# A change to a kernel

A Trainium2 kernel in raw Bass. Each change is traced through the code before it is run; then its result is given, and at the end why.

## The inputs

From the reference program:

~~~python
D_MODEL = 1024
BATCH = 1
SEQ = 256
DEPTH = 2
N_MIXERS = 2
SSM_EXPAND = 2
SSM_D_INNER = SSM_EXPAND * D_MODEL
SSM_HEADDIM = 64
SSM_N_HEADS = SSM_D_INNER // SSM_HEADDIM
SSM_N_GROUPS = 8
SSM_HEADS_PER_GROUP = SSM_N_HEADS // SSM_N_GROUPS
SSM_D_STATE = 128
SSM_CONV_K = 4
SSM_CHUNK = 128
SSM_CONV_DIM = SSM_D_INNER + 2 * SSM_N_GROUPS * SSM_D_STATE
SSM_IN_DIM = SSM_D_INNER + SSM_CONV_DIM + SSM_N_HEADS
ATTN_HEAD_DIM = 64
ATTN_N_HEADS = D_MODEL // (2 * ATTN_HEAD_DIM)
ATTN_V_DIM = 2 * ATTN_HEAD_DIM
ATTN_QKV_DIM = 3 * D_MODEL
ROT_DIM = ATTN_HEAD_DIM // 4
ROPE_THETA = 500000.0
Q_BLOCK = 128
MOE_GROUPS = 4
MOE_EXPERTS_PER_GROUP = 8
MOE_N_EXPERTS = MOE_GROUPS * MOE_EXPERTS_PER_GROUP
MOE_TOP_K = 2
MOE_D_FF = 512
MOE_BLOCK = 128
DEEPNORM_ALPHA = (2 * DEPTH) ** 0.25
DEEPNORM_BETA = (8 * DEPTH) ** -0.25
NORM_EPS = 1e-5
N_SSM_LAYERS = (DEPTH + N_MIXERS - 1) // N_MIXERS
N_ATTN_LAYERS = DEPTH // N_MIXERS
N_META = 16
EXPAND = 2
BLOCK = 128
def setup_inputs(seed=0):
    out = dict(first_inputs(seed))
    for name, value in second_inputs(seed + 1).items():
        if name != "x":
            out[name + "_2"] = value
    return out
def setup_inputs(seed=0):
    import zlib
    import numpy as np
    out = dict(_drawn_inputs(seed))
    spreads = {}
    factors = {'ssm_d': 5.437,
     'ssm_norm_w': 3.256,
     'attn_lam_k2': 3.53,
     'attn_subln_w': 5.825,
     'norm_g_2': 6.636,
     'mla_g_q_lat_2': 8.0,
     'mla_g_kv_lat_2': 8.0,
     'mla_g_qn_2': 8.0,
     'mla_g_kn_2': 8.0,
     'swa_g_qn_2': 8.0,
     'swa_g_kn_2': 8.0,
     'swa_sink_2': 8.0,
     'lru_b_a_2': 64.0,
     'lru_b_x_2': 63.924,
     'lru_conv_b_2': 8.0}
    for name, (base, spread) in spreads.items():
        noise = np.random.default_rng([zlib.crc32(name.encode()), seed]).standard_normal(out[name].shape)
        drawn = base * np.exp(spread * noise) if base else spread * noise
        out[name] = jnp.asarray(drawn.astype(out[name].dtype))
    for name, factor in factors.items():
        out[name] = (out[name] * factor).astype(out[name].dtype)
    return out
~~~

## The kernel

This version passes the check below. Parts that the changes do not touch are left out, as marked.

~~~python
import itertools
import math
from contextlib import ExitStack
import numpy as np
import concourse.bass as bass
from concourse import mybir
ALU = mybir.AluOpType
ACT = mybir.ActivationFunctionType
AXX = mybir.AxisListType.X
F32 = mybir.dt.float32
F32R = mybir.dt.float32r
BF16 = mybir.dt.bfloat16
# ... lines 13 to 20 left out
NE = 32
# ... lines 22 to 43 left out
    def __init__(self, sem, keys, after=None):
        self.sem, self.keys, self.raised, self.after = sem, list(keys), 0, after
# ... lines 46 to 69 left out
        before, self.gone[id(b)], self.at[key] = self.gone.get(id(b)), gone, b
# ... lines 71 to 87 left out
def bc(ap, axis, n):
# ... lines 89 to 91 left out
    return a.broadcast_to(s)
def area(t, at, shape):
    n = int(np.prod(shape))
    ap = t[:, at:at + n]
    if len(shape) == 2:
        ap = ap.rearrange("p (a b) -> p a b", a=shape[0])
    elif len(shape) == 3:
        ap = ap.rearrange("p (a b c) -> p a b c", a=shape[0], b=shape[1])
    elif len(shape) == 4:
        ap = ap.rearrange("p (a b c d) -> p a b c d", a=shape[0], b=shape[1], c=shape[2])
    return ap
class Arena:
    def __init__(self, t, size, at=0):
        self.t, self.size, self.at = t, size, at
    def __call__(self, *shape):
        n = int(np.prod(shape))
        assert self.at + n <= self.size, (self.at, n, self.size)
        a = area(self.t, self.at, shape)
        self.at += n
        return a
def build(nc, A, out):
    ctx = ExitStack()
    with ctx:
# ... lines 115 to 144 left out
        lnb = sb("lnb", [128, 2, 1024])
        with nc.sbuf_tensor("hr", [128, 2, 2, 1024], F32R) as hr:
            pass
        big = sb("big", [128, 16 * 272])
# ... lines 149 to 151 left out
        work = sb("work", [128, 7680])
# ... lines 153 to 172 left out
        consts, late, ln_in, small_in, stored = sem("consts"), sem("late"), sem("ln_in"), sem("small_in"), sem("stored")
# ... lines 174 to 180 left out
        ln_out = Sig(sem("ln_out"), [k + (i,) for k in NORMS for i in range(2)])
# ... lines 182 to 202 left out
        L2, P16 = range(2), range(NE // 2)
        rank_mm, ranked = sig("rank_mm", L2, range(2)), sig("ranked", L2, range(2))
        cnt_mm, flagged = sig("cnt_mm", L2), sig("flagged", L2)
        listed, tabled = sig("listed", L2, (-1, 0, 1) + tuple(range(2, NE // 2, 2))), then(acum_mm, L2)
        high_in, low_in = sig("high_in", L2), sig("low_in", L2)
        slot_mm, swt_in = sig("slot_mm", L2, P16), sig("swt_in", L2, P16)
        yh = Sig(sem("yh"), [(l, p, n) for l, p, n in each(L2, P16, range(2)) if n or p < NE // 2 - 1])
        gat_mm, xg0, xg1 = sig("gat_mm", L2, P16, range(2)), sig("xg0", L2, P16), sig("xg1", L2, P16)
# ... lines 211 to 214 left out
        ys0, ys1, spr_mm = sig("ys0", L2, P16), sig("ys1", L2, P16[:-1]), sig("spr_mm", L2, P16[:-1])
        last_mm = Sig(sem("last_mm"), [(l, n, t) for l, t, n in each(L2, range(2), range(2))])
# ... lines 217 to 319 left out
        MOE_CHUNKS = [(name, p, a) for p in range(NE // 2 - 2) for name in ("mg", "mu", "md") for a in range(2)] + [
            (name, p, a) for names in (("mg", "mu"), ("md",)) for p in (NE // 2 - 2, NE // 2 - 1) for name in names
# ... lines 322 to 344 left out
        ring.add(("lat", 0), 1, lat_mm(1, 0), E)
        ring.add(("lat", 1), 1, lat_mm(1, 1), E)
        ring.add(("eg", 0), 1, eg_mm(3), E)
        ring.add(("uq", 0), 1, pq_mm(1, 1), E)
        ring.add(("ukv",), 1, pk_mm(3, 1), E)
        ring.add(("uq", 1), 1, pq_mm(3, 1), E)
        ring.add(("eg", 1), 1, eg_mm(7), E)
        ring.add(("eg", 2), 1, eg_mm(11), E)
        ring.add(("sq", 0), 1, pq_mm(5, 2), E)
        ring.add(("skv",), 1, pk_mm(4, 2), E)
        ring.add(("eg", 3), 1, eg_mm(15), E)
        ring.add(("sq", 1), 1, pq_mm(7, 2), E)
        ring.add(("eo", 0, 0), 1, eo_mm(0, 0, 2, 0), E)
        for n, k0 in ((0, 8), (1, 0), (1, 8)):
            ring.add(("eo", n, k0), 1, eo_mm(n, k0, 1 if n and k0 else 2, 0), E)
        for cb in range(8):
            if cb == 0 or cb == 4:
                if cb == 0:
                    ring.add(("ow", 0), 1, og_mm(0, 1), E)
                ring.add(("lru", cb // 4), 1, lr_mm(cb + 3, 7), E)
            if cb < 7:
                ring.add(("ow", cb + 1), 1, og_mm(cb + 1, 1), E)
        ring.add(("oo", 0, 0), 1, oo_mm(1, 1, 256), E)
        ring.add(("oo", 0, 1), 1, oo_mm(1, 1, 256), E)
        ring.last(ring.chunks["lru", 1][0])
        ring.add(("oo", 1, 1), 1, oo_mm(1, 1, 256), E)
        ring.add(("oo", 1, 0), 1, oo_mm(1, 1, 256), E)
        ygT = area(big, 0, (16, 256))
        m = Arena(small, 704)
        dt, dtA, acum, nega, expa, dte = m(2, 32), m(2, 32), m(2, 32), m(32), m(2, 32), m(32)
        t1, t2 = m(2, 32), m(2, 32)
        ssq, rsg = m(4), m(4)
        wzdt = area(big, 0, (8, 288))
        def wo(hf, n):
            return kview(8, 512)(ring.view("wo", hf, n))
        def wflat(hf, n):
            return ring.view("wo", hf, n)[:, 0:3584]
        wsumv = ring.view("sum")[:, 0:3584]
        def ya(t, hf):
            return ygT[:, hf:14:2, t * 128:(t + 1) * 128]
        m = Arena(work, 7680)
        acT = m(256)[0:32]
        zs, cv, cs = m(2, 2, 256), m(4, 256), m(2, 4, 256)
        xdt, xD, yv = m(2, 256), m(2, 256), m(2, 256)
        dec = m(2, 4, 128)
        segr = lnb
        ysum = area(work, 2304, (7, 128))
        xde, Bl, S0 = m(256), m(128), m(256)
        m = Arena(small, 704)
        st, mv, rs_ = m(2, 2, 6), m(2, 2), m(2)
        m(2)
        gl, el, mk, rk, pick, tmp = m(2, 8), m(2, 32), m(2, 32), m(2, 32), m(2, 2, 32), m(2, 32)
        wg, oh = pick[:, 0], pick[:, 1]
        mx, mi, s4, mxg, shift = m(2, 8), m(2, 8), m(2, 8), m(2, 8), m(40)
        wres, wtmp = m(2, 32), m(2, 32)
        slot, wsl = m(2, 4), m(2)
        wsum = wtmp.rearrange("p t e -> p (t e)")[:, 0:40]
        m = Arena(work, 7680)
        m(1792)
        token, scaled = m(128).bitcast(BF16), m(128)
        xgT, sg, hs, hT = m(2, 8, 256), m(512), m(512), m(4, 128)
        hT15 = hs.rearrange("p (f s) -> p f s", f=4)
        xR = xgT[:, 1]
        ys = area(big, 0, (1024,))
        mst = small[:, 696:700]
        aside = [big[:, 0:2048], big[:, 2048:4096]]
# ... lines 411 to 417 stand in the diff
        mxs, sums, ss = [m(2, 2), m(2, 2)], [m(2, 2), m(2, 2)], m(4, 2)
        u4 = [m(2, 64) for _ in range(4)]
        m = Arena(work, 7680)
        qs, ks_, vs_ = m(2, 512), m(2, 512), [m(2, 512), m(2, 512)]
        ae = [m(2, 384), m(2, 384)]
        aT, osb = [m(3, 128), m(3, 128)], m(4, 2, 128)
        oT = area(big, 0, (8, 256))
        qT = [area(big, 2048, (4, 256)), area(big, 3072, (4, 256))]
        kT = [area(ring_t[:, NSLOT - 1, :], i * 1024, (4, 256)) for i in range(2)]
        m = Arena(small, 704)
        m(32)
        zss, zrs = m(3, 2), m(4)
        s2 = [m(3, 2), m(3, 2)]
        mxn, sm, esk = [m(3), m(3)], [m(3), m(3)], m(3)
        spl, sp2, sp3 = m(32), m(32), m(32)
# ... lines 433 to 439 stand in the diff
        lat, junk = area(work, m.at, (3, 704)), area(work, m.at + 2112, (384,))
        sqb_q, uq = m(3, 2, 192), m(3, 2, 64)
        es, pt = [m(3, 272), m(3, 272)], [m(3, 272), m(3, 272)]
        RQ, RK = m(3, 2, 64), m(3, 2, 64)
        tail = ring_t[:, NSLOT - 2:NSLOT, :].rearrange("p s n -> p (s n)")
        m = Arena(tail, 8192)
        UQ, UK = m(3, 2, 192), m(3, 2, 192)
        vb = [m(3, 2, 128), m(3, 2, 128)]
        QN, KN = [m(2, 272), m(2, 272)], [m(2, 272), m(2, 272)]
        QR, KR = [m(272), m(272)], [m(272), m(272)]
        QM, KM, VM = m(3, 4, 16), m(3, 4, 16), m(2, 128)
        yT = area(big, 0, (16, 272))
        rt = lnb[:, :, :].rearrange("p a b -> p (a b)")
        squares = [sqb_q, area(rt, 576, (3, 2, 192))]
        cM, sM = area(rt, 0, (3, 32)), area(rt, 96, (3, 32))
        cS, sS = area(rt, 192, (3, 64)), area(rt, 384, (3, 64))
        m = Arena(work, 7680)
        xc, sgt = [m(2, 272), m(2, 272)], [m(2, 272), m(2, 272)]
        rr, tu, hf = [m(2, 2, 272), m(2, 2, 272)], m(2, 2, 272), m(2, 2, 272)
        m = Arena(tail, 8192)
        ii, aa, tt = ([m(2, 2, 272), m(2, 2, 272)] for _ in range(3))
        ysum2 = m(6, 128)
        wsum2 = [lnb[:, :, :].rearrange("p a n -> p (a n)"), area(work, 6528, (1024,))]
        def oo(hf, n):
            return kview(8, 512)(ring.view("oo", hf, n))
        def oflat(hf, n, c0=0, c1=3072):
            return ring.view("oo", hf, n)[:, c0:c1]
        def yo(t, hf):
            return yT[:, hf:12:2, 16 + t * 128:144 + t * 128]
        def flat(x):
            return x.rearrange("p a b c -> p (a b c)")
        gate_b, up_b, th_b, row_b = ps[0], ps[1], ps[1], ps[2:4]
        BEHIND = {2: 1, 4: 2}
        def gat_b(s):
            return (gate_b, up_b) if s in BEHIND else row_b
        macc = [[ps[4], ps[5]], [ps[6], ps[7]]]
        oacc = {"p1": ps[2], "p6": ps[2], "p7": ps[2], "p5": ps[3], "c12": ps[3], "p3": ps[3],
                "p2": ps[7], "c11": ps[7], "c22": ps[5], "c21": ps[7], "p4": ps[7]}
        ab, eb, ob = Banks(ps), Banks(ps), Banks(ps)
        def tensor_warm(e, bank, n):
            for i in range(n):
                e.matmul(bank[:, :], identb, negU.rearrange("p a b -> p (a b)"), start=True, stop=True)
        def tensor_turn(e, s, t, n, bank):
            for k in range(4):
                i = e.transpose(bank[:, k * 128:k * 128 + 128], h[:, t, (4 * n + k) * 128:(4 * n + k + 1) * 128], ident)
            i.then_inc(*turned.up(s, t, n))
        rank_b, count_b = [ps[5]], [ps[4]]
        def tensor_in(e, g, part):
            i = g % 2
            wv = kview(8, 512)(ring.view("w", g))
            wb = kview(8, 512)(ring.view("BC", g // 2))
            half, j = part // 2, part % 2
            if half < 2:
                w0 = kview(8, 128)(ring.view("w", 0)[:, 1024 * j:1024 * j + 1024])
                lw = (wv[:, :, 256 + 128 * j:384 + 128 * j] if g else w0) if half == 0 else \
                    wb[:, :, 256 * j + 128 * i:256 * j + 128 * i + 128]
                if g == 0:
                    for ks in (range(4), range(4, 8)):
                        if half == 0:
                            e.wait_ge(first_in[j], 16)
                            e.wait_ge(x_in[ks[0] // 4], 16)
                        elif j == 0:
                            e.wait_ge(*(ring("BC", 0) if ks[0] else (bc_in, 16)))
                        last = project(e, ps[2 + half][:, j * 256:(j + 1) * 256], lambda k: lw[:, k, :],
                                       lambda k: xS[:, k, :], ks, start=ks[0] == 0, stop=ks[0] == 4)
                else:
# ... lines 506 to 533 left out
        def tensor_scan(e, g, part):
# ... lines 535 to 551 left out
            elif part == 1:
                if g == 0:
# ... lines 554 to 556 left out
                    for t in range(2):
                        b = ps[4 + t]
                        e.matmul(b[:, :], identb, negU.rearrange("p a b -> p (a b)"), start=True, stop=True)
                        for hh in range(4):
                            last = e.matmul(b[:, hh * 128:(hh + 1) * 128],
                                            dtA[:, t, hh:hh + 1].broadcast_to([128, 128]),
# ... lines 563 to 666 left out
        def tensor_gather(e, l, s, parts=(0, 1)):
# ... lines 668 to 672 left out
            for i in parts:
                b = gat_b(s)[i]
                if s == 0:
                    e.wait_ge(*ln_out(f"m{l}", 1, i))
                    tensor_gather_tile(e, 1, i).then_inc(*gat_mm.up(l, 0, i))
# ... lines 678 to 695 left out
                last.then_inc(*gat_mm.up(l, s, i))
# ... lines 697 to 706 left out
        OLD_ROWS = {(NE // 2 - 2, "mu", 0): (0, 0), (NE // 2 - 2, "mu", 1): (0, 1),
                    (NE // 2 - 1, "mg", 0): (1, 0), (NE // 2 - 1, "mg", 1): (1, 1)}
# ... lines 709 to 761 left out
        def tensor_down(e, l, p, ns=(0, 1)):
            e.wait_ge(*hT_in(l, p))
            hx_ = hT15 if p == NE // 2 - 1 else hT
            for n in ns:
# ... lines 766 to 776 left out
                b, s = row_b[n], 1 if p < 2 else 3 if p == 2 else min(p + 2, NE // 2 - 1)
# ... lines 778 to 790 left out
        def tensor_spread(e, l, p, parts=SUMS):
            e.wait_ge(*swt_in(l, p))
            if p == NE // 2 - 1:
# ... lines 794 to 803 left out
            if parts[-1] == (1, 1):
                last.then_inc(*spr_mm.up(l, p))
        def tensor_moe(e, l):
            tensor_gather(e, l, 0)
            for p in P16:
# ... lines 809 to 823 left out
                elif p < NE // 2 - 2:
# ... lines 825 to 829 left out
                elif p == NE // 2 - 2:
# ... lines 831 to 843 left out
            tensor_spread(e, l, NE // 2 - 1)
# ... lines 845 to 862 left out
        def crowded(e, l, body, own, keys, go, v):
            paired, turns = body is sync_crowded, body is tensor_crowded or body is scalar_crowded
            with e.If(v):
# ... lines 866 to 870 left out
                with e.Fori(0, NE // 2 if paired else NE) as i:
# ... lines 872 to 888 left out
        def tensor_crowded(e, l, i, x):
# ... lines 890 to 892 left out
            for t in range(2):
# ... lines 894 to 897 left out
                for f in range(4):
                    last = e.transpose(ps[2][:, f * 128:(f + 1) * 128], hx[:, f * 128:(f + 1) * 128], ident)
                last.then_inc(*xp.up(t, "T"))
                e.wait_ge(*xd(t, "hT"))
                for n in range(2):
                    project(e, macc[t][n][:, :], lambda f: hTx[:, f, :], lambda f: wdv[:, 4 * n + f, :],
                            range(4), start=False, stop=False).then_inc(*xp.up(t, f"d{n}"))
        def scalar_crowded(e, l, i, x):
            xp, xd, xa = Sig(x_pe, X_PE), Sig(x_dve, X_DVE), Sig(x_act, X_ACT)
            for t in range(2):
# ... lines 908 to 910 left out
                e.activation(gx, ps[0][:, :], ACT.Silu).then_inc(*xa.up(t))
        def vector_crowded(e, l, i, x):
            xp, xd, xa = Sig(x_pe, X_PE), Sig(x_dve, X_DVE), Sig(x_act, X_ACT)
            for t in range(2):
                e.wait_ge(*xa(t))
                e.wait_ge(*xp(t, "u"))
                e.tensor_tensor(hx, gx, ps[1][:, :], ALU.mult).then_inc(*xd.up(t, "x"))
                e.wait_ge(*xd(t, "x"))
                e.tensor_scalar(hx, hx, wres[:, t, 0:1], None, ALU.mult).then_inc(*xd.up(t, "h"))
                e.wait_ge(*xp(t, "T"))
                e.tensor_copy(hTx, ps[2][:, :].rearrange("p (f s) -> p f s", f=4)).then_inc(*xd.up(t, "hT"))
# ... lines 922 to 1539 left out
                    last = e.matmul(eb["oo", own][:, 0:w], yT[:, k, 16 + t * 128:144 + t * 128], oo(k % 2, n)[:, k // 2, c:c + w],
                                    start=own == "g" and k == 12, stop=k == ks[-1], skip_group_check=True)
                if ks[-1] == 15:
                    last.then_inc(*oo_mm.up(n, t, c))
        def tensor_odd(e):
            e.wait_ge(*zT_in(1, 0, 1))
            tensor_odd_first(e, "oc", 0, 144)
            tensor_rms(e, 1, 1)
            tensor_odd_first(e, "og", 0, 144)
            eb.give(eb["eo", 1, 1], eo_in(1, 1))
            e.wait_ge(*zT_in(1, 1, 1))
            tensor_odd_first(e, "oc", 144, 272)
            tensor_odd_first(e, "og", 144, 272)
            for cb in range(8):
                tensor_odd_gates(e, cb)
                if cb < 7:
                    tensor_odd_conv(e, cb + 1)
                    tensor_odd_gate(e, cb + 1)
            for name in SEVEN:
                tensor_odd_mix(e, name)
            e.wait_ge(*y_in(6))
            tensor_odd_late(e, (12, 13))
            e.wait_ge(*y_in(7))
            tensor_odd_late(e, (14, 15))
        def tensor(e):
            e.wait_ge(*zeroed("ones"))
            for i in range(14):
                e.matmul(ps[6][:, 0:128], ones[:, :], ones[:, :], start=True, stop=True)
            for part in range(4):
                tensor_in(e, 0, part)
            tensor_first_gate(e)
            e.wait_ge(ident_in, 16)
            for g in range(8):
                for part in range(4):
                    tensor_scan(e, g, part)
                    if g == 7:
                        tensor_mix(e, ("p1", "p5", "p2", "p6")[part])
                    elif part < 3:
                        tensor_in(e, g + 1, 2 * part)
                        if g + part == 0:
                            tensor_decay(e)
                        tensor_in(e, g + 1, 2 * part + 1)
            for name, t, n in (("c11", 0, 0), ("c22", 1, 1), ("c12", 0, 1), ("c21", 1, 0)):
                tensor_last_group(e, name, t, n)
            for name in ("p3", "p7", "p4"):
                tensor_mix(e, name)
            tensor_router(e, 0, (ps[0], ps[2]), (ps[1], ps[4]), ps[6])
            tensor_ranks(e, 0, rank_b[0], count_b[0], ps[6], ps[1])
            tensor_moe(e, 0)
            tensor_attention(e)
            ab.skip(3)
            banks = []
            for what in ("lg0", "lg1", "turn0", "turn1"):
                b, gone = ab.take((what,), routed(1))
                if gone:
                    e.wait_ge(*gone)
                banks.append(b)
            tensor_router(e, 1, banks[0:2], banks[2:4], ab["acc", 0, 0])
            rank_b.append(ab["acc", 0, 1])
            count_b.append(banks[3])
            tensor_ranks(e, 1, rank_b[1], count_b[1], ab["acc", 0, 0])
            tensor_moe(e, 1)
            tensor_even(e)
            tensor_odd(e)
        def scalar_turned(e, s, t, n, bank):
            e.wait_ge(*turned(s, t, n))
# ... lines 1606 to 1612 stand in the diff
                e.wait_ge(*mm_off(g - 2))
            e.activation(cs[:, g % 2], cv, ACT.Silu).then_inc(*cs_in.up(g))
        def scalar_z(e, g):
            e.wait_ge(*mm_z(g))
            if g > 1:
                e.wait_ge(*gated(g - 2))
            e.activation(zs[:, g % 2].rearrange("p t n -> p (t n)"), ps[7][:, :], ACT.Silu).then_inc(*zs_in.up(g))
        def scalar_rows(e, g):
            e.dma_start(segr[:, g % 2, :], acum_rows[4 * g:4 * g + 4].rearrange("h l -> (h l)").unsqueeze(0)
                        .broadcast_to([128, 1024])).then_inc(rows_in[g % 2], 16)
        def scalar_mamba(e):
            e.wait_ge(consts, 48)
            e.activation(nega, R("a_log"), ACT.Exp).then_inc(*nega_e.up(0))
            scalar_cs(e, 0)
            e.wait_ge(*dt_abs(0))
            e.activation(t1, t1, ACT.Exp, scale=-1.0).then_inc(*as_.up())
            e.wait_ge(*as_())
            e.activation(t2, t1, ACT.Ln, bias=1.0).then_inc(*dt_ln.up(0))
            e.wait_ge(*mm_z(0))
            e.activation(zs[:, 0, 0], ps[7][:, 0:256], ACT.Silu).then_inc(*as_.up())
            e.activation(zs[:, 0, 1], ps[5][:, 0:256], ACT.Silu).then_inc(*zs_in.up(0))
            e.wait_ge(*acT_in(0))
            e.dma_start(acum_rows, acT).then_inc(rows_out, 16)
            e.wait_ge(*dte_d(0))
            e.activation(dte, dte, ACT.Exp).then_inc(*as_.up())
            e.activation(expa, acum, ACT.Exp).then_inc(*expa_e.up(0))
            for g in range(8):
                e.wait_ge(*mm_cb(g))
                if g:
                    e.wait_ge(*mm_S(g - 1))
                e.copy(Bl, ps[1][:, 0:128]).then_inc(*Bl_in.up(g))
                for t in range(2):
                    e.wait_ge(*dec_d(g, t))
                    e.activation(dec[:, t], dec[:, t], ACT.Exp).then_inc(*dec_e.up(g, t))
                if g == 0:
                    e.wait_ge(rows_out, 32)
                    scalar_rows(e, 1)
                    scalar_rows(e, 2)
                elif g < 6:
                    scalar_rows(e, g + 2)
                elif g == 7:
                    load_ln(e, 0)
                e.wait_ge(*mm_S(g))
                e.copy(S0, ps[6][:, 0:256]).then_inc(*S0_in.up(g))
                e.wait_ge(*gated(g))
                e.activation(xD[:, 0], yv[:, 0], ACT.Square, accum_out=ssq[:, 0:1]).then_inc(*as_.up())
                e.activation(xD[:, 1], yv[:, 1], ACT.Square, accum_out=ssq[:, 1:2]).then_inc(*y_sq.up(g))
                if g < 7:
                    scalar_cs(e, g + 1)
                    scalar_z(e, g + 1)
                e.wait_ge(*tr_y(g))
                e.activation(ygT[:, 2 * g, :], ps[4][:, 0:256], ACT.Copy, scale=C("norm_w", 2 * g)).then_inc(*as_.up())
                e.activation(ygT[:, 2 * g + 1, :], ps[4][:, 256:512], ACT.Copy,
                             scale=C("norm_w", 2 * g + 1)).then_inc(*ygT_in.up(g))
            e.wait_ge(late, 64)
            e.wait_ge(*mm_off(6))
            e.wait_ge(*cs_in(7))
            e.activation(cv[0:16].rearrange("p a b -> p (a b)"), hm[0:16], ACT.Square, scale=1.0 / 32,
                         accum_out=mst[0:16, 0:1]).then_inc(*z_sq.up(0, 2))
            e.wait_ge(*z_rs(0, 2))
            e.activation(hm[0:16], hm[0:16], ACT.Copy, scale=mst[0:16, 0:1]).then_inc(*mz_in.up(0))
        def scalar_mixed(e, l, turn):
            for t in range(2):
                for n in range(2):
                    scalar_turned(e, f"m{l}", t, n, turn[n])
            if l == 0:
# ... lines 1679 to 1691 left out
        def scalar_gathered(e, l, s):
            e.wait_ge(*gat_mm(l, s, 1))
            e.copy(gathered(s, 1), gat_b(s)[1][:, :].rearrange("p (k n) -> p k n", k=4 if s < 2 else 2)
                   ).then_inc(*xg1.up(l, s))
        def scalar_rows_high(e, l, p):
            e.wait_ge(*swt_in(l, p))
            if p:
                e.wait_ge(*spr_mm(l, p - 1))
# ... lines 1700 to 1703 left out
        def scalar_moe(e, l):
            scalar_gathered(e, l, 0)
            for p in P16:
# ... lines 1707 to 1711 left out
                if p == NE // 2 - 1:
# ... lines 1713 to 1718 left out
                if p == 0 or 2 < p < NE // 2 - 2:
                    scalar_gathered(e, l, p + 2 if p else 1)
                if p == NE // 2 - 1:
                    e.wait_ge(*swt_in(l, p))
                    e.wait_ge(*spr_mm(l, p - 1))
# ... lines 1724 to 1728 left out
                elif p < NE // 2 - 2:
# ... lines 1730 to 1819 left out
        def scalar_square(e, s, t, n):
            e.wait_ge(*(eo_in(n, t) if s else ln_out("f1", t, n)))
            e.activation(zt[t][:, n * 512:(n + 1) * 512] if s else zjunk[2 * t + n], hrows(t)[:, n * 512:(n + 1) * 512], ACT.Square, scale=1.0 / 32,
# ... lines 1823 to 2147 left out
                if g < 7:
                    vector_conv(e, g + 1, 0)
                if g == 0:
                    for t in range(2):
                        e.wait_ge(*mm_seg(t))
                        e.tensor_tensor(dec[:, t], ps[4 + t][:, :].rearrange("p (h l) -> p h l", h=4),
                                        bc(acum[:, t, hs_], 2, 128), ALU.subtract).then_inc(*dec_d.up(g, t))
                e.wait_ge(*mm_cb(g))
                e.wait_ge(*Bl_in(g))
                for t in range(2):
                    e.wait_ge(*dec_e(g, t))
                    e.tensor_tensor(dec[:, t], dec[:, t], bc(ps[1][:, 128 + 128 * t:256 + 128 * t], 1, 4),
                                    ALU.mult).then_inc(*(vs.up() if t == 0 else dec_in.up(g)))
                if g < 7:
                    vector_conv(e, g + 1, 1)
                else:
                    vector_mix(e)
                e.wait_ge(*mm_y(g))
                if g:
                    e.wait_ge(*tr_y(g - 1))
                e.wait_ge(*xd_in(g))
                e.tensor_tensor(yv, ps[0][:, :].rearrange("p (t n) -> p t n", t=2), xD, ALU.add).then_inc(*yv_in.up(g))
                e.wait_ge(*mm_off(g))
                e.tensor_tensor(xde.rearrange("p (h q) -> p h q", h=4),
                                ps[6][:, 0:256].rearrange("p (h q) -> p h q", h=4),
                                bc(expa[:, 1, hs_], 2, 64), ALU.mult).then_inc(*off_in.up(g))
                e.wait_ge(*off_in(g))
                e.wait_ge(*yv_in(g))
                e.tensor_tensor(yv[:, 1], yv[:, 1], xde, ALU.add).then_inc(*vs.up())
                e.wait_ge(*vs())
                e.wait_ge(*zs_in(g))
                e.tensor_tensor(yv, yv, zs[:, i], ALU.mult).then_inc(*gated.up(g))
                e.wait_ge(*y_sq(g))
                e.tensor_scalar(rsg[:, 0:2], ssq[:, 0:2], 1.0 / 256, EPS1, ALU.mult, ALU.add).then_inc(*y_var.up(g))
                e.wait_ge(*gated(g))
                e.wait_ge(*y_rs(g))
                e.tensor_scalar(yv[:, 0], yv[:, 0], rsg[:, 0:1], None, ALU.mult).then_inc(*vs.up())
                e.tensor_scalar(yv[:, 1], yv[:, 1], rsg[:, 1:2], None, ALU.mult).then_inc(*y_norm.up(g))
        def vector_residual(e, t, n, acc, done):
            hh = h[:, t, n * 512:(n + 1) * 512]
            e.wait_ge(*done(t, n))
            e.scalar_tensor_tensor(out=hh, in0=hh, scalar=ALPHA, in1=acc[n][:, :], op0=ALU.mult,
                                   op1=ALU.add).then_inc(*vs.up())
        def vector_stats(e, t, n):
            e.wait_ge(*vs())
            e.bn_stats(st[:, t, n, :], h[:, t, n * 512:(n + 1) * 512]).then_inc(*vs.up())
        def vector_stats_sum(e, t, n, done):
            e.wait_ge(*done(t, n))
            e.bn_stats(st[:, t, n, :], macc[t][n][:, :]).then_inc(*vs.up())
        def vector_ln_sum(e, s, t, done):
            for n in range(2):
                vector_stats_sum(e, t, n, done)
            vector_ln_var(e, s, t)
            vector_ln_rest(e, s, t)
        def vector_ln(e, s, t, acc, done):
            for n in range(2):
                vector_residual(e, t, n, acc, done)
                vector_stats(e, t, n)
            vector_ln_var(e, s, t)
            vector_ln_rest(e, s, t)
        def vector_ln_var(e, s, t):
            e.wait_ge(*vs())
            e.bn_aggr(mv[:, t, :], st[:, t, :, :].rearrange("p a b -> p (a b)")).then_inc(*vs.up())
            e.wait_ge(*vs())
            e.tensor_scalar(rs_[:, t:t + 1], mv[:, t, 1:2], EPS1, None, ALU.add).then_inc(*ln_var.up(s, t))
        def vector_ln_gain(e, s, t):
# ... lines 2214 to 2227 stand in the diff
            vector_ln_bias(e, s, t)
        def vector_ln_mixed(e, l, acc, done):
            s = f"m{l}"
            w8 = work[:, 0:320].rearrange("p (k n) -> p k n", k=8)
            e.tensor_tensor(w8, wrt[:, l], bc(C(f"lb{l}", 0, 8), 2, 40), ALU.mult).then_inc(*vs.up())
            e.wait_ge(*vs())
            e.tensor_reduce(wsum, w8.rearrange("p k n -> p n k"), AXX, ALU.add).then_inc(*gained.up(l, "w"))
            if l == 0:
                vector_mixed_rows(e)
            else:
                vector_ln(e, s, 0, acc[0], done)
                for n in range(2):
                    vector_residual(e, 1, n, acc[1], done)
                    vector_stats(e, 1, n)
                vector_ln_var(e, s, 1)
            e.wait_ge(ln_in, 16 * (1 + 2 * l))
            for n in range(2):
                c_ = slice(512 * n, 512 * n + 512)
                e.scalar_tensor_tensor(out=h[:, 1, c_], in0=h[:, 1, c_], scalar=mv[:, 1, 0:1], in1=lnb[:, 0, c_],
                                       op0=ALU.subtract, op1=ALU.mult).then_inc(*gained.up(l, n))
        def vector_largest(e, t, x, mx):
            e.max(mx[:, t, :], x).then_inc(*vs.up())
            e.wait_ge(*vs())
            e.max_index(mi[:, t, :].bitcast(U32), mx[:, t, :], x).then_inc(*vs.up())
            e.wait_ge(*vs())
        def vector_route(e, l, bank):
            iota, ingroup = R("iota")[:, 0:32], R("ingroup")
            for t in range(2):
                at = mi[:, t, :].bitcast(U32)
                lg = bank[t][:, 0:40]
                e.wait_ge(*lg_mm(l, t))
                if t == 0:
                    e.tensor_copy(shift, bank[0][:, 128:168]).then_inc(*vs.up())
                    groups, experts = lg[:, 0:8], lg[:, 8:40]
                else:
                    e.wait_ge(*ln_rs(f"m{l}", 1))
                    groups, experts = gl[:, 1, :], tmp[:, 1, :]
                    e.scalar_tensor_tensor(out=groups, in0=lg[:, 0:8], scalar=rs_[:, 1:2],
                                           in1=shift[:, 0:8], op0=ALU.mult, op1=ALU.add).then_inc(*vs.up())
                    e.scalar_tensor_tensor(out=experts, in0=lg[:, 8:40], scalar=rs_[:, 1:2],
                                           in1=shift[:, 8:40], op0=ALU.mult, op1=ALU.add).then_inc(*vs.up())
                    e.wait_ge(*vs())
                vector_largest(e, t, groups, mxg)
                if t:
                    e.wait_ge(*rank_mm(l, 0))
                    vector_rank(e, l, 0)
                    vector_lists(e, l, 0, (0,))
                e.tensor_tensor(el[:, t, :], ingroup, bc(at[:, 0], 1, 32), ALU.not_equal).then_inc(*vs.up())
                e.wait_ge(*vs())
                e.scalar_tensor_tensor(out=el[:, t, :], in0=el[:, t, :], scalar=LOW, in1=experts, op0=ALU.mult,
                                       op1=ALU.add).then_inc(*vs.up())
                e.wait_ge(*vs())
                vector_largest(e, t, el[:, t, :], mx)
                e.tensor_tensor(pick[:, :, t, :], bc(iota, 1, 2), bc(at[:, 0:2], 2, 32), ALU.is_equal).then_inc(*vs.up())
                e.wait_ge(*vs())
                e.tensor_tensor(mk[:, t, :], pick[:, 0, t, :], pick[:, 1, t, :], ALU.add).then_inc(*chosen.up(l, t))
                if t == 0:
                    e.tensor_scalar(gl[:, 0, 0:4], lg[:, 0:4], mxg[:, 0, 0:1], None, ALU.subtract).then_inc(*vs.up())
        def vector_subs(e, l):
            e.tensor_scalar(gl[:, 1, 0:4], gl[:, 1, 0:4], mxg[:, 1, 0:1], None, ALU.subtract).then_inc(*g_sub.up(l))
            e.tensor_tensor(s4[:, :, 3], mx[:, :, 1], mx[:, :, 0], ALU.subtract).then_inc(*e_sub.up(l))
        def vector_gates(e, l):
            e.wait_ge(*g_exp(l))
            e.tensor_reduce(s4[:, :, 1], gl[:, :, 0:4], AXX, ALU.add).then_inc(*vs.up())
            e.wait_ge(*vs())
            e.wait_ge(*e_exp(l))
# ... lines 2294 to 2311 left out
        def vector_lists(e, l, s, tiles=(0, 1)):
            iota64 = R("iota")[:, 0:64]
            if s > 4:
                e.wait_ge(*gat_mm(l, s - 3, 1))
# ... lines 2316 to 2339 left out
        def vector_rows(e, l, p, n):
            if p == NE // 2 - 1:
                e.wait_ge(*dn_mm(l, p, n))
                e.wait_ge(*spr_mm(l, p - 1))
# ... lines 2344 to 2351 left out
        def vector_gathered(e, l, s):
            e.wait_ge(*gat_mm(l, s, 0))
            e.tensor_copy(gathered(s, 0), gat_b(s)[0][:, :].rearrange("p (k n) -> p k n", k=4 if s < 2 else 2)
                          ).then_inc(*xg0.up(l, s))
        def vector_moe(e, l):
# ... lines 2357 to 2376 left out
            for p in P16:
# ... lines 2378 to 2395 left out
                if p + 2 < NE // 2:
                    vector_gathered(e, l, 1 if p == 0 else p + 2)
                if p + 1 < NE // 2:
                    vector_slots(e, l, p + 1)
                if p % 2 and p + 3 < NE // 2:
                    vector_lists(e, l, p + 3)
                if p == NE // 2 - 1:
# ... lines 2403 to 2407 left out
                elif p < NE // 2 - 2:
# ... lines 2409 to 2570 left out
        def vector_norm(e, i, u, between=()):
            T = 2 if 0 < u < 4 else 3
# ... lines 2573 to 2592 left out
            c_, s_ = bc(ct[:, 0:T], 2, 2), bc(st_[:, 0:T], 2, 2)
            f = squares[i].rearrange("p t j d -> p (t j d)")
            v = [area(f, k * 384, (3, 2, half))[:, 0:T] for k in range(3)] + [uq[:, 0:T, :, 0:half]]
            e.wait_ge(small_in, 32)
            e.tensor_tensor(v[0], x1, c_, ALU.mult).then_inc(*vs.up())
            e.tensor_tensor(v[1], x2, s_, ALU.mult).then_inc(*vs.up())
            e.tensor_tensor(v[2], x1, s_, ALU.mult).then_inc(*vs.up())
            e.tensor_tensor(v[3], x2, c_, ALU.mult).then_inc(*vs.up())
# ... lines 2601 to 2869 left out
        def gpsimd(e):
# ... lines 2871 to 2873 left out
            for t in range(2):
                pool_rsqrt(e, rs_[:, t:t + 1], ln_var("m0", t), ln_rs.up("m0", t))
            for t in range(2):
                pool_rsqrt(e, rs_[:, t:t + 1], ln_var("f0", t), ln_rs.up("f0", t))
            for hg, hp in each(range(2), range(2)):
                pool_rsqrt(e, ss[:, 2 * hp:2 * hp + 2, :], sl_var(hg, hp), sl_rs.up(hg, hp))
            for t in range(2):
                pool_rsqrt(e, rs_[:, t:t + 1], ln_var("m1", t), ln_rs.up("m1", t))
            pool_rsqrt(e, rs_[:, 0:1], ln_var("f1", 0), ln_rs.up("f1", 0))
# ... lines 2883 to 2891 left out
            pool_rsqrt(e, rs_[:, 1:2], ln_var("f1", 1), ln_rs.up("f1", 1))
# ... lines 2893 to 2896 left out
            e.memset(pt[0][:, 2, :], 0.0).then_inc(*gs.up())
            e.wait_ge(*gs())
            e.memset(pt[1][:, 2, :], 0.0).then_inc(*padded.up(0))
            for u in range(5):
                T = 2 if 0 < u < 4 else 3
                if u:
                    pool_rsqrt(e, s2[0][:, 0:T], nr_var(0, u), nr_rs.up(0, u))
                else:
                    pool_rsqrt(e, s2[0], nr_var(0, 0), nr_rs.up(0, 0))
                if u < 4:
                    e.wait_ge(*kp_in(0))
                    e.wait_ge(*pk_mm(u, T - 1))
                    e.tensor_copy(UK[:, 0:T, :, 128:192], bc(kp[:, 0:T], 2, 2)).then_inc(*kp_u.up(u))
                pool_rsqrt(e, s2[0][:, 0:T], nr_var(1, u), nr_rs.up(1, u))
            for u in range(5, 8):
                pool_rsqrt(e, s2[0], nr_var(0, u), nr_rs.up(0, u))
            for t in (2, 0, 1):
                pool_rsqrt(e, zrs[:, t:t + 1], z_var(1, t), z_rs.up(1, t))
            for cb in range(8):
                e.wait_ge(*lr_in(cb, 7))
                e.wait_ge(*oc_in(cb, 1))
                e.tensor_tensor(ii[cb % 2], ii[cb % 2], bc(xc[cb % 2], 2, 2), ALU.mult).then_inc(*ix_in.up(cb))
        def sync_load(e, w, *key):
            if ring.before(*key):
                e.wait_ge(*ring.before(*key))
            e.dma_start(ring.view(*key)[:, 0:w.shape[-1]], w).then_inc(ring(*key)[0], 16)
        def sync_part(e, w, c, landed, *key):
            e.dma_start(ring.view(*key)[:, c], w[:, c]).then_inc(landed, 16)
        def sync_aside(e, w, gone, halves=(0, 1), place=aside, landed=aside_in):
            e.wait_ge(*gone)
            for half in halves:
                e.dma_start(place[half], w[:, 2048 * half:2048 * half + 2048]).then_inc(landed, 16)
        def sync_moe(e, l):
            weights = {"mg": A["wg"], "mu": A["wu"], "md": A["wd"]}
            for name, p, a in MOE_CHUNKS:
                    if (name, p, a) not in ASIDE:
                        w = weights[name]
                        if (name, p, a) == ("md", 1, 0) and l:
                            sync_aside(e, A["wg"][l, 0, 1], sc_mm(7, 1), (1,))
                        if (name, p, a) == ("mg", 2, 0):
                            if l:
                                sync_aside(e, A["wg"][l, 0, 1], ao_mm(1, 1, 1), (0,))
                            else:
                                sync_aside(e, A["wg"][l, 0, 1], out_mm("p4"))
                            sync_aside(e, A["wu"][l, 0, 1], lg_mm(l, 1), (0,), beside, beside_in)
                            if l == 0:
                                e.wait_ge(*z_mm(0, 2, 0))
                                sync_part(e, A["wg"][EARLY[1:]], slice(3072, 4096), ring(*EARLY)[0], *EARLY)
                            sync_aside(e, A["wu"][l, 0, 1], ln_out(f"m{l}", 1, 1), (1,), beside, beside_in)
                        if (name, p, a) == ("mg", 2, 1):
                            sync_aside(e, A["wd"][l, 0, 1], gate_mm(l, 0, 1))
                        if (name, l, p, a) == EARLY:
                            e.wait_ge(*ring.before(*EARLY))
                            sync_part(e, w[l, p, a], slice(0, 3072), ring(*EARLY)[0], *EARLY)
                            continue
                        if (name, p, a) == PARTED:
                            for half in range(2):
                                e.wait_ge(*gate_mm(l, 1, half - 1))
                                sync_part(e, w[l, p, a], slice(2048 * half, 2048 * half + 2048), ring(name, l, p, a)[0],
                                          name, l, p, a)
                        elif name == "md" and (p, a) in HALVED:
                            e.wait_ge(*ring.before(name, l, p, a))
                            sync_part(e, w[l, p, a], slice(0, 2048), half_in[p, a][0], name, l, p, a)
                            if (p, a) == HALVED[-1]:
                                sync_part(e, w[l, p, a], slice(2048, 3072), quarter_in, name, l, p, a)
                                sync_part(e, w[l, p, a], slice(3072, 4096), ring(name, l, p, a)[0], name, l, p, a)
                            else:
# ... lines 2964 to 2970 stand in the diff
            e.wait_ge(*dn_mm(l, NE // 2 - 1, 1))
            crowded(e, l, sync_crowded, None, None, x_go_sp, e.value_load(flag(l)))
        def sync(e):
            for j in range(2):
                half = slice(1024 * j, 1024 * j + 1024)
                e.dma_start(xl[:, half], A["xT"][:, half]).then_inc(x_in[j], 16)
                e.dma_start(ring.view("w", 0)[:, half], A["w_x0"][j]).then_inc(first_in[j], 16)
            sync_part(e, A["w_bc"][0], slice(0, 2048), bc_in, "BC", 0)
            sync_part(e, A["w_bc"][0], slice(2048, 4096), ring("BC", 0)[0], "BC", 0)
            e.dma_start(col[:, :], A["col"]).then_inc(consts, 16)
            e.dma_start(row[:, :], A["row"].broadcast_to([128, NROW])).then_inc(consts, 16)
            e.dma_start(cB[:, :, :].bitcast(U16), A["cB"]).then_inc(consts, 16)
            e.dma_start(wzdt.rearrange("p k n -> p (k n)"), A["w_z0dt"]).then_inc(ring("w", 0)[0], 16)
            e.dma_start(cF[:, :, :], A["cF"]).then_inc(ident_in, 16)
            for g in range(1, 8):
                sync_load(e, A["w_xz"][g - 1], "w", g)
                if g == 1:
                    e.dma_start(hm[0:16], A["meta"]).then_inc(late, 16)
                    e.dma_start(posi[:, :], A["pos"]).then_inc(late, 16)
                    e.dma_start(wrt[:, :, :, :].rearrange("p l k n -> p (l k n)"), A["wr"]).then_inc(late, 16)
                    e.dma_start(swm[:, :, :].bitcast(U16), A["swm"]).then_inc(late, 16)
                if g == 4:
                    e.wait_ge(*mm_conv(0, 1))
                    for t in range(2):
                        e.dma_start(h[:, t, :], A["x"][0, t * 128:t * 128 + 128, :]).then_inc(x_in[0], 16)
                if g % 2 == 0:
                    sync_load(e, A["w_bc"][g // 2], "BC", g // 2)
            for hf, n, _ in WO:
                sync_load(e, A["ssm_out"][2 * hf + n], "wo", hf, n)
            sync_moe(e, 0)
            for hg, w in QKV_LOADS:
                sync_load(e, A["w_qkv"][3 * hg + w], "qkv", hg, w)
                if (hg, w) == (1, 0):
                    sync_crowds(e, 0)
            for n in range(2):
                sync_load(e, A["attn_out"][n], "ao", n)
            sync_moe(e, 1)
            if ring.before("lat", 0):
                e.wait_ge(*ring.before("lat", 0))
            sync_part(e, A["w_lat0"], slice(0, 2048), bc_in, "lat", 0)
            sync_part(e, A["w_lat0"], slice(2048, 4096), ring("lat", 0)[0], "lat", 0)
            sync_load(e, A["w_lat1"], "lat", 1)
            sync_load(e, A["w_eg"][0], "eg", 0)
            sync_load(e, A["w_uq"][0], "uq", 0)
            sync_load(e, A["w_ukv"], "ukv")
            sync_crowds(e, 1)
            sync_load(e, A["w_uq"][1], "uq", 1)
            sync_load(e, A["w_eg"][1], "eg", 1)
            sync_load(e, A["w_eg"][2], "eg", 2)
            sync_load(e, A["w_sq"][0], "sq", 0)
            sync_load(e, A["w_skv"], "skv")
            sync_load(e, A["w_eg"][3], "eg", 3)
            sync_load(e, A["w_sq"][1], "sq", 1)
            for n in range(2):
                for k0 in (0, 8):
                    sync_load(e, A["even_out"][k0 // 4 + n], "eo", n, k0)
            for cb in range(8):
                if cb == 0:
                    sync_load(e, A["w_odd"][0], "ow", 0)
                if cb % 4 == 0:
                    sync_load(e, A["w_lru"][cb // 4], "lru", cb // 4)
                if cb < 7:
                    sync_load(e, A["w_odd"][cb + 1], "ow", cb + 1)
            for hf, n in ((0, 0), (0, 1), (1, 1), (1, 0)):
                sync_load(e, A["odd_out"][2 * hf + n], "oo", hf, n)
            e.wait_ge(stored, 80)
# ... lines 3037 to 3052 left out
def host_layout(I):
# ... lines 3054 to 3109 left out
    D["lnp"] = c(np.stack([np.stack([I["ln_mix_g"][0], I["ln_mix_b"][0]]), np.stack([I["ln_ffn_g"][0], I["ln_ffn_b"][0]]),
# ... lines 3111 to 3161 left out
    I = {k: np.asarray(v) for k, v in inputs.items()}
# ... lines 3163 to 3173 left out
~~~

## The check

Each version is built for the chip and then run in the instruction-level simulator with its race detector on. The run must end, and the outputs must be finite and agree with the reference within bounds. A version can fail by a data race, a semaphore race, a deadlock, NaN or inf, wrong values, a read of memory that it has not written, or a refusal by the build. The simulator fills memory that was never written with NaN and refuses most reads of bytes that still belong to an earlier tile.

## Change 1, to the kernel above

~~~diff
--- before.py
+++ after.py
@@ -411,7 +411,8 @@
         beside = [xgT[:, 1].rearrange("p k n -> p (k n)"), lnb[:, :, :].rearrange("p a n -> p (a n)")]
         def rows_of(s, t):
             return sr[:, s // 2 % 2, t, 128 * (s % 2):128 * (s % 2) + 128]
-        gx, hx, hTx = area(big, 2048, (512,)), area(big, 2560, (512,)), area(big, 3072, (4, 128))
+        gx, hx, hTx = area(work, 2048, (512,)), area(work, 2560, (512,)), area(work, 3072, (4, 128))
+        lnf = area(big, 1024, (2, 1024))
         m = Arena(small, 704)
         cosT, sinT, ang, a2 = m(2, 8), m(2, 8), m(2, 8), m(2, 8)
         pf, lp, lam = m(2), m(2), m(4)
@@ -433,7 +434,7 @@
         zt = [area(work, 4608 + t * 1024, (1024,)) for t in range(3)]
         xTu = [area(work, 4608 + t * 1024, (8, 128)) for t in range(2)]
         zdiag = [area(work, 6656 + t * 128, (128,)) for t in range(2)]
-        zjunk = [area(big, 1024 + i * 512, (512,)) for i in range(4)]
+        zjunk = [area(big, i, (512,)) for i in (0, 512, 3072, 3584)]
         m = Arena(work, 7680)
         kp = m(3, 64)
         cqT, ckT = m(3, 384), m(2, 384)
@@ -1606,7 +1607,7 @@
             e.copy((xR if s[0] == "m" else xT)[:, 4 * n:4 * n + 4, t * 128:(t + 1) * 128],
                    bank[:, :].rearrange("p (k t) -> p k t", k=4)).then_inc(*xT_in.up(s, t, n))
         def load_ln(e, i):
-            e.dma_start(lnb[:, :, :], A["lnp"][i:i + 1, :, :].broadcast_to([128, 2, 1024])).then_inc(ln_in, 16)
+            e.dma_start(lnf if i % 2 else lnb[:, :, :], A["lnp"][i:i + 1, :, :].broadcast_to([128, 2, 1024])).then_inc(ln_in, 16)
         def scalar_cs(e, g):
             e.wait_ge(*conv(g, 1))
             if g > 1:
@@ -2214,14 +2215,15 @@
             e.wait_ge(ln_in, 16 * {"m0": 1, "f0": 2, "m1": 3, "f1": 4}[s])
             for n, c_ in enumerate((slice(0, 512), slice(512, 1024))):
                 e.scalar_tensor_tensor(out=h[:, t, c_], in0=macc[t][n][:, :] if s[0] == "f" else h[:, t, c_],
-                                       scalar=mv[:, t, 0:1], in1=lnb[:, 0, c_],
+                                       scalar=mv[:, t, 0:1], in1=(lnf if s[0] == "f" else lnb)[:, 0, c_],
                                        op0=ALU.subtract, op1=ALU.mult).then_inc(*vs.up())
         def vector_ln_bias(e, s, t, ns=(0, 1)):
             e.wait_ge(*vs())
             e.wait_ge(*ln_rs(s, t))
             for n in ns:
                 c_ = slice(512 * n, 512 * n + 512)
-                e.scalar_tensor_tensor(out=h[:, t, c_], in0=h[:, t, c_], scalar=rs_[:, t:t + 1], in1=lnb[:, 1, c_],
+                e.scalar_tensor_tensor(out=h[:, t, c_], in0=h[:, t, c_], scalar=rs_[:, t:t + 1],
+                                       in1=(lnf if s[0] == "f" else lnb)[:, 1, c_],
                                        op0=ALU.mult, op1=ALU.add).then_inc(*ln_out.up(s, t, n))
         def vector_ln_rest(e, s, t):
             vector_ln_gain(e, s, t)
@@ -2964,7 +2966,7 @@
                                 sync_part(e, w[l, p, a], slice(2048, 4096), ring(name, l, p, a)[0], name, l, p, a)
                         else:
                             sync_load(e, w[l, p, a], name, l, p, a)
-            e.wait_ge(*spr_mm(l, NE // 2 - 2))
+            e.wait_ge(*gat_mm(l, NE // 2 - 1, 1))
             load_ln(e, 2 * l + 1)
         def sync_crowds(e, l):
             e.wait_ge(*flagged(l))
~~~

### Trace

1. The hunks in order:
 - `gx`, `hx`, `hTx` move from `big` 2048..3584 to `work` 2048..3584. A new view `lnf` covers `big` 1024..3072.
 - `zjunk` moves from `big` 1024..3072 to starts 0, 512, 3072 and 3584.
 - `load_ln` writes `lnf` for odd i and `lnb` for even i, still on `ln_in`.
 - `vector_ln_gain` and `vector_ln_bias` read `lnf` when `s[0] == "f"`.
 - The sync wait before `load_ln(e, 2 * l + 1)` changes from `spr_mm(l, 14)` to `gat_mm(l, 15, 1)`.

2. Views and shapes. `big` has 16 * 272 = 4352 columns. `lnf` row 0, the gain, is 1024..2048, and row 1, the bias, is 2048..3072. The DMA source broadcasts to [128, 2, 1024], which is `lnf`'s shape. In the vector ops `lnf[:, 0, c_]` is [128, 512] from partition 0, like `h`. For the f norm, in0 of the gain is in PSUM and in1 in SBUF, so there is one PSUM tensor input, which the Trainium skill's PSUM page allows on VectorE. No new storage is allocated. Nothing here is illegal.

3. Which norm reads which load? Loads 0 to 3 serve m0, f0, m1 and f1, and the waits are `16 * {"m0": 1, "f0": 2, "m1": 3, "f1": 4}[s]`. Odd loads 1 and 3 are f0 and f1, exactly the names that choose `lnf`. `vector_ln_mixed` keeps `lnb[:, 0, c_]` with `ln_in` at 16 * (1 + 2l), which is 16 or 48, so loads 0 and 2. The names agree, and `lnf` is written before its first read.

4. What else lives in `big` 1024..3072 when load 1 is issued? The view `aside` is `big[:, 0:2048]` and `big[:, 2048:4096]`. It receives `wg[l, 0, 1]`, then `wd[l, 0, 1]` after `gate_mm(l, 0, 1)`; both belong to pair 0. The tensor queue finishes pair 0 before the gather for s = 15, and the Trainium skill's TensorE page states that matmuls start and complete in program order. The increment of `gat_mm(l, 15, 1)` therefore follows those reads.

5. There is a hidden alias. `with nc.sbuf_tensor("hr", [128, 2, 2, 1024], F32R) as hr: pass` frees `hr` at once, and `big` is allocated next, so `hr`'s 4096 columns appear to share `big`'s first 4096. If `hr` is the gather source in layer l, the last reader is the gather for s = 15. `parts=(0, 1)` issues part 0 before part 1, and `last.then_inc(*gat_mm.up(l, s, i))` sits on the matmul. Waiting for part 1 of s = 15 covers all gathers. The gather lines are partly left out, but the printed increment is the last one in the sequence.

6. Does pair 15 write under the load? `ys = area(big, 0, (1024,))` ends at column 1024, where `lnf` begins. `vector_rows` for p = 15 waits for `dn_mm` and `spr_mm(l, 14)` and concerns pair 15's rows; `hT15` is in `work`. So `ys` and the incoming DMA are disjoint. The old wait on spread 14 guarded `lnb`, which the odd load no longer touches, so dropping it leaves no unprotected write of `lnb` by this DMA.

7. The crowded path. Old `hx` and `gx` in `big` 2048..3072 would have destroyed `lnf`'s bias, since `sync_moe` loads it before `sync_crowds`. The new places in `work` run 2048..3584. The MoE arena is 1792 skipped, then 128 for `token`, 128 for `scaled`, so `xgT` starts at 2048; its half 0 is 2048..4096 and its half 1, which is `xR`, is 4096..6144. Then `sg` ends at 6656, `hs` at 7168, `hT` at 7680. The new views lie wholly in `xgT[:, 0]`. Does a pair's matmul still read that half? `scalar_crowded` writes `gx` from `ps[0]`, a product of tensor work issued after the normal pairs, whose in-order completion covers those reads. The operand lines of the first products in `tensor_crowded` are left out; nothing printed shows them reading `xgT[:, 0]`. Later, `vs_` starts at `work` 2048, but attention follows f0, which follows the crowded sums in `macc`.

8. Can attention write `big` while f0 of tile 1 still reads `lnf`? `qT[0]` is `big` 2048..3072, the bias, and `oT` is `big` 0..2048, covering the gain. `qT` is made from projections of the transposed `h`, which wait for `turned` and so for `ln_out("f0", t, n)`. A tile-0 write of `qT` could come early only if its producer chain skips the vector queue behind tile 1's bias. The attention lines that would show the chain are left out. Any rotation or norm step there on the vector engine is queued behind both f0 tiles, and `oT` comes after scores over all keys. No printed line shows an early write.

9. For f1, `scalar_square` with s = 0 waits only for `ln_out("f1", t, n)` and writes `zjunk[2 * t + n]`. For t = 0 this can run while tile 1 still reads `lnf`. The new starts 0 and 512 end at 1024, and 3072 and 3584 end at 4096. They miss 1024..3072 on both sides, so the overlap that the old starts would have made is gone. Columns 0..1024 held `ys`, last read by the spread of pair 15, which precedes `macc` completion and thus `ln_out("f1", ...)`. `yT` spans all of `big`, but is produced after the even-layer products.

10. The semaphore `ln_in`. Load 1 is issued after `gat_mm(0, 15, 1)`, long after m0 passed 16: `gat_mm(l, 0, i)` waits for `ln_out("m0", 1, i)`. Load 3 follows `gat_mm(1, 15, 1)`, after m1 passed 48. Two loads would have to be in flight together for the counts to mix, and load 2's issue point is left out and unaltered. The full multiples of 16 therefore still name one load each.

11. Deadlock: `gat_mm(l, 15, 1)` comes from the tensor queue before pair 15's down product. At this place sync has issued all MoE chunks, so the gather needs nothing that sync issues later. The new wait is met earlier than the old one.

12. Weighing: no failure follows from the printed lines. The riskiest new access is the early DMA into `big` 1024..3072, closed by `e.wait_ge(*gat_mm(l, NE // 2 - 1, 1))` and in-order tensor completion; a residual doubt is the unseen `qT` writer. The forecast is that the version passes.

Verdict before the run: it passes the check (chance of passing: 77 in 100).

### Result

The version failed with a data race.

~~~text
RaceCondition: Single-core race (core 0)
WRITE(big) without proper synchronization with prior op READ(big) which is PE instruction #3530, but this WRITE is only synchronized with PE instructions through #3529.
Prior Instruction I-5013 :  PE Matmult wait:S[ys0]>=32 out=[dt.float32@ps6_set:[[512, 128], [1, 512]]] in=[dt.float32@big_set:[[4352, 128], [1, 512]], dt.float32@swt_set+384:[[512, 128], [1, 128]]] start_tensor_calc=False stop_tensor_calc=True tile_size=(128, 128) tile_position=(0, 0)  update:S[last_mm]++1
Current Instruction I-11364 : ACT Activation wait:S[ln_out]>=13 out=[dt.float32@big_set:[[4352, 128], [1, 512]], dt.float32@small_set+32:[[704, 128], [1, 1]]] in=[dt.float32@h_set:[[2048, 128], [1, 512]], 0, 0.03125, 0] func=ActivationFunctionType.Square  update:S[act_step]++1
~~~

## Trying a fix

The ACT `Square` writes `big` 0..512, which is `zjunk[0]`, after `S[ln_out]>=13`. Three norms of four increments precede f1, so 13 is only `ln_out("f1", 0, 0)`. PE #3530 reads `ys` at the same columns into ps6, `macc[1][0]`: row tile 1 of pair 15's spread. Tile 0's norm needs only ps4 and ps5, so ACT knows PE only through #3529. Change 1 set this off by starting `zjunk` at 0 and 512; `zjunk[1]` has the same slip against the read of `ys` 512..1024 into ps7. A repair must keep tile 0's squares off both `ys` and `lnf`. Exchanging the pairs does so: tile 0 takes 3072 and 3584, and tile 1, whose norm follows both tile-1 sums, takes 0 and 512. An extra wait would only delay tile 0.

~~~diff
--- before.py
+++ after.py
@@ -435,5 +435,5 @@
         xTu = [area(work, 4608 + t * 1024, (8, 128)) for t in range(2)]
         zdiag = [area(work, 6656 + t * 128, (128,)) for t in range(2)]
-        zjunk = [area(big, i, (512,)) for i in (0, 512, 3072, 3584)]
+        zjunk = [area(big, i, (512,)) for i in (3072, 3584, 0, 512)]
         m = Arena(work, 7680)
         kp = m(3, 64)
~~~

Tile 0's squares now miss `ys` and both rows of `lnf`. Tile 1's squares overwrite `ys` only after `ln_out("f1", 1, n)`, which the vector queue raises after both tile-1 sums. Columns 3072..4096 are written somewhat earlier than before, but their printed users, `aside` and the gather source, finish before the last spread. No count or space total changes. An unseen user of those columns, or a later fault behind this one, is the remaining risk, and a small one. Chance of passing: 87 in 100.

The patched version passed the check.

The run confirms that exchanging the pairs cures the fault, with no wait added and the change kept whole; the patched version was not run on a chip. That `zjunk[1]` raced as well was not shown by a separate run. The forecast's "their printed users, `aside` and the gather source" leaves out `ygT` of the first mixer, `qT[1]`, used in attention before this layer's MoE, and the later `yT`; that the gather source lies there is a guess at left-out lines. The forecast's "must" is too strict as well: a wait of tile 0's squares for tile 1's matmuls on `ys` would also order the writes.

## Why change 1 failed

The rule, from the race message, is that a write needs an order after every earlier reader of its bytes, and here a signal that follows only tile 0's matmuls gives none after tile 1's later ones. Before the change the scratch began at column 1024, past the end of `ys`. The Trainium skill's overview calls unsynchronized access a real hazard: a late matmul would sum squares into tile 1. Whether chip timing reaches that was not run.

The trace in hindsight. Step 9 went wrong. It says: "Columns 0..1024 held `ys`, last read by the spread of pair 15, which precedes `macc` completion and thus `ln_out("f1", ...)`." That treats `macc` completion as one event. Earlier the same step noted that the t = 0 Square can run while tile 1 still reads `lnf`, yet it applied this only to `lnf`.

The printed code shows the gap: `last_mm` lists tile 0 before tile 1, and `vector_stats_sum` waits `done(t, n)` for its own tile, so `ln_out("f1", 0, n)` need not cover tile 1's reads of `ys`. Which signal `done` names for f1 stands in left-out lines; the message settles that the order is missing. For tile 1 the step's sentence holds, and the patched version relies on it there. Step 12 carried the error on when it said that no failure follows from the printed lines. It named the `lnf` DMA as the riskiest access, and the message does not complain of that DMA.

To carry over. When a scratch buffer moves onto another operand's bytes and its write waits on a per-tile signal, check that the signal, or some other order, puts the write after that operand's readers for every tile, not only the tile that raised it.
